# A change to a kernel

A Trainium2 kernel in raw Bass. Each change is traced through the code before it is run; then its result is given, and at the end why.

## The inputs

From the reference program:

~~~python
D_MODEL = 1024
BATCH = 1
SEQ = 512
DEPTH = 2
DEC_BATCH = 8
DEC_SEQ = 8
PAST_LEN = 1024
PAGE_SIZE = 128
HEAD_DIM = 64
MIX_WIDTH = D_MODEL
H_A = (MIX_WIDTH // 2) // HEAD_DIM
D_A = H_A * HEAD_DIM
D_B = MIX_WIDTH - D_A
G_B = 8
DG_B = D_B // G_B
H_C = (MIX_WIDTH // 2) // HEAD_DIM
D_C = H_C * HEAD_DIM
D_D = MIX_WIDTH - D_C
CHUNK = 128
QBLOCK = 128
CONV_W = 3
D_FF = 4 * D_MODEL
N_EVEN = (DEPTH + 1) // 2
N_ODD = DEPTH // 2
EPS = 1e-6
FORGET_BIAS = 2.0
EVEN_WIDTHS = (D_A, D_A, D_A, H_A, D_B, D_B)
ODD_WIDTHS = (D_C, D_C, D_C, D_D, D_D, D_D)
kernel_name = "fox_sgu_stickbreak_shortconv_decoder_step"
~~~

The reference program's inputs, by name, type and shape:

~~~text
x_prompt: float32 [1, 512, 1024]
x_sample: float32 [8, 8, 1024]
cache_fox_k: float32 [1, 80, 128, 8, 64]
cache_fox_v: float32 [1, 80, 128, 8, 64]
cache_fox_logf: float32 [1, 80, 128, 8]
cache_sb_k: float32 [1, 80, 128, 8, 64]
cache_sb_v: float32 [1, 80, 128, 8, 64]
state_conv: float32 [1, 8, 2, 512]
page_table: int32 [8, 8]
g_mix: float32 [2, 1024]
g_mlp: float32 [2, 1024]
g_final: float32 [1024]
w_up: float32 [2, 1024, 4096]
w_down: float32 [2, 4096, 1024]
w_in_even: float32 [1, 1024, 2568]
b_forget: float32 [1, 8]
sgu_g: float32 [1, 512]
sgu_b: float32 [1, 512]
w_spatial: float32 [1, 8, 128, 128]
b_spatial: float32 [1, 8, 128]
w_out_even: float32 [1, 1024, 1024]
w_in_odd: float32 [1, 1024, 3072]
conv_w: float32 [1, 3, 512]
w_out_odd: float32 [1, 1024, 1024]
~~~

## The kernel

This version passes the check below. Parts that the changes do not touch are left out, as marked.

~~~python
import concourse.bass as bass
from concourse import mybir
from contextlib import ExitStack
def trunk(nc, x_prompt, x_sample, cache_fox_k, cache_fox_v, cache_fox_logf, cache_sb_k, cache_sb_v, state_conv,
          page_table, g_mix, g_mlp, g_final, w_up, w_down, w_in_even, b_forget, sgu_g, sgu_b, w_spatial,
          b_spatial, w_out_even, w_in_odd, conv_w, w_out_odd,
          y_prompt, y_sample, p_fox_k, p_fox_v, p_fox_logf, p_sb_k, p_sb_v, p_conv,
          s_fox_k, s_fox_v, s_fox_logf, s_sb_k, s_sb_v, s_conv, s_sgu_v):
    F32, F32R, I32 = mybir.dt.float32, mybir.dt.float32r, mybir.dt.int32
    ALU, ACT, AX = mybir.AluOpType, mybir.ActivationFunctionType, mybir.AxisListType
    ds = bass.ds
    P = 128
    NP = x_prompt.shape[1]
    NB, NT = x_sample.shape[0], x_sample.shape[1]
    NS = NB * NT
# ... lines 16 to 19 left out
    TT = NP // P
    NH, HD = cache_fox_k.shape[3], cache_fox_k.shape[4]
    DA = NH * HD
    CT = DA // P
    POOL = cache_fox_k.shape[1]
    PG = page_table.shape[1]
# ... lines 26 to 29 left out
    NEG = -1e30
    HT = NH * NT
# ... lines 32 to 39 left out
    with ctx:
# ... lines 41 to 57 left out
        R = place("R", [P, T], F32)
        SQS = place("SQS", [P, T], F32)
        TMP = place("TMP", [P, 2, T], F32)
        ident = place("ident", [P, P], F32)
        ones = place("ones", [P, P], F32)
        ones_r = place("ones_r", [P, P], F32R)
        upto = place("upto", [P, P], F32)
        after = place("after", [P, P], F32)
        after_r = place("after_r", [P, P], F32R)
        before = place("before", [P, P], F32)
# ... lines 68 to 70 left out
        seq_before = place("seq_before", [NS, NB, NT], F32)
        seq_neg_causal = place("seq_neg_causal", [NS, NB, NT], F32)
        seq_neg_strict = place("seq_neg_strict", [NS, NB, NT], F32)
# ... lines 74 to 77 left out
        pages = place("pages", [1, NB * PG], I32)
# ... lines 79 to 85 left out
        D_past = place("D_past", [P, NB, PG, NH], F32)
# ... lines 87 to 94 left out
        KR = place("KR", [P, 4, DA], F32)
# ... lines 96 to 119 left out
        KTS = place("KTS", [P, 2, 4 * P], F32)
# ... lines 121 to 126 left out
        SC = 5 * 2 * P
        S_ = place("S_", [P, SC], F32)
        l_addr = at[0]
        L_ = place("L_", [P, SC], F32)
        MD = place("MD", [P, TT, P], F32R, l_addr)
# ... lines 132 to 136 left out
        RD = place("RD", [P, NP], F32)
        SS = place("SS", [P, (PG + 1) * HT], F32)
        SL = place("SL", [P, (PG + 1) * HT], F32)
        QB = place("QB", [P, CT, NB, 2, NT], F32)
        NBI = place("NBI", [NS, NB, NH, NT], F32)
        SUF = place("SUF", [P, PG, HT], F32, at[0] - 2048)
        OS = place("OS", [P, CT, NS], F32)
        B = [ctx.enter_context(nc.psum_tensor(f"B{i}", [P, 512], F32)) for i in range(4)]
        B4 = ctx.enter_context(nc.psum_tensor("B4", [P, 512], F32))
        B5 = ctx.enter_context(nc.psum_tensor("B5", [P, 512], F32))
        B6 = ctx.enter_context(nc.psum_tensor("B6", [P, 512], F32))
        B7 = ctx.enter_context(nc.psum_tensor("B7", [P, 512], F32))
        B = B + [B4, B5, B6, B7]
        OFF = [0, 512, 1024, 896]
        WID = [NP - P * j for j in range(TT)]
        def sc_bank(j, lo, n):
            o = OFF[j] + lo
            return B[o // 512][:, o % 512:o % 512 + n]
        S = {}
# ... lines 156 to 169 left out
        for L in range(2):
            sems(f"nat_turned{L}", f"nat_dve{L}", f"nat_act{L}", *[f"k_in{L}_{i}" for i in range(4)], f"v_in{L}",
                 f"k_turned{L}", f"kt_copied{L}", f"v_used{L}", f"prompt_av{L}",
                 f"dec_out{L}", f"q_block{L}")
        sems("os_high", "os_low", "qk_high", "qk_low", "v_high", "v_low", "o_high", "o_low", "scores", "shifted", "probs", "p_high", "p_low", "dec_shifted", "dec_probs", "dec_av", "prompt_out",
# ... lines 175 to 194 left out
        cache_k = [cache_fox_k, cache_sb_k]
# ... lines 196 to 210 left out
        def _(sp):
            sp.dma_start(XN[:, 0:TT, :], x_prompt[0].rearrange("(i p) d -> p i d", p=P)).then_inc(S["x_in"], 16)
            sp.dma_start(XN[0:NS, TT, :], x_sample.rearrange("b t d -> (b t) d")).then_inc(S["x_in"], 16)
            sp.dma_start(pages[0:1, :], page_table.rearrange("(o a) b -> o (a b)", o=1)).then_inc(S["pt_in"], 16)
            sp.dma_start(vec_rows[0:2 * KT, :], g_mix.rearrange("l (k p) -> (l k) p", p=P)).then_inc(S["vec_in"], 16)
            sp.dma_start(vec_rows[2 * KT:4 * KT, :], g_mlp.rearrange("l (k p) -> (l k) p", p=P)).then_inc(S["vec_in"], 16)
            sp.dma_start(vec_rows[4 * KT:5 * KT, :], g_final.rearrange("(k p) -> k p", p=P)).then_inc(S["vec_in"], 16)
            sp.dma_start(vec_rows[5 * KT:n_vec, :], conv_w[0].rearrange("w (k p) -> (w k) p", p=P)).then_inc(S["vec_in"], 16)
            sp.dma_start(bf[:, :], b_forget[0:1, :].partition_broadcast(P)).then_inc(S["small_in"], 16)
            sp.wait_ge(S["pt_in"], 16)
            for q in range(NB * PG):
                v = sp.value_load(pages[0:1, q:q + 1], min_val=0, max_val=POOL - 1)
                sp.dma_start(lf_raw[q:q + 1, :, :], cache_fox_logf[0][ds(v, 1)]).then_inc(S["lfp_in"], 16)
            def load_weights(view, col0):
                def body(g, i, u, more):
                    sp.wait_ge(S["w_low"], g + 1)
                    sp.dma_start(WR[u][:, :, :], view[:, :, ds(i * P + col0, P)]).then_inc(S[f"w_loaded{u}"], 16)
                return body
            for L in range(2):
                if L == 0:
                    sp.dma_start(WF[:, :, :], in_v[0][:, :, FCOL:FCOL + NH]).then_inc(S["wf_in"], 16)
                unit_loop(sp, load_weights(in_v[L], 0), G_IN[L], 3 * CT)
                unit_loop(sp, load_weights(in_v[L], FCOL + (NH if L == 0 else 0)), G_IN[L] + 3 * CT, n_b[L])
                if L == 0:
                    sp.wait_ge(S["lf_suffixed"], 1)
                    sp.wait_ge(S["d_past"], 1)
                    sp.dma_start(WSN[:, :, :], w_spatial[0].rearrange("g t s -> t g s")).then_inc(S["sgu_in"], 16)
                    sp.dma_start(g_row[:, :], sgu_g[0:1, :].partition_broadcast(P)).then_inc(S["sgu_in"], 16)
                    sp.dma_start(b_row[:, :], sgu_b[0:1, :].partition_broadcast(P)).then_inc(S["sgu_in"], 16)
# ... lines 240 to 251 stand in the diff
                            sp.wait_ge(S["sgu_out"], 4)
                        if j == 0:
                            sp.wait_ge(S[f"v_used{L}"], s + 1)
                        sp.dma_start(VR[:, j, :], cache_v[L][0][ds(v, 1)].rearrange("o p h d -> (o p) (h d)")
# ... lines 256 to 264 stand in the diff
                    view = up_v[L] if kind == "up" else dn_v[L][grp]
                    unit_loop(sp, load_weights(view, grp * DM if kind == "up" else 0), g, KT)
                    g += KT
            sp.wait_ge(S["stored"], N_STORES * 16)
            sp.wait_ge(S["stored_kn"], 4 * 16)
        @block.gpsimd
        def _(pool):
            g = nc.gpsimd
            for t in (ident, neg_causal, neg_strict, seq_neg_causal, seq_neg_strict, step_rep):
                g.memset(t[:], 0.0)
            for t in (ones, upto, after, before, seq_upto, seq_before, seq_same):
# ... lines 276 to 326 left out
        def _(act):
            A = nc.scalar.activation
            nc.scalar.preload_act_table_set("natural_log_exp_and_others")
            act.sem_inc(S["evac_act"], 2)
            def cut_high(g, u, in_loop=True):
# ... lines 332 to 335 left out
                A(WH[u][:], WR[u][:], ACT.Copy).then_inc(S["w_high"], 1)
            def next_high(g, i, u, more, g0):
# ... lines 338 to 340 left out
                it = i - u if isinstance(i, int) else None
                act.wait_ge(S[f"w_loaded{1 - u}"], loads_after(g, u))
                act.wait_ge(S["unit_done"], g + 1)
                A(WH[1 - u][:], WR[1 - u][:], ACT.Copy).then_inc(S["w_high"], 1)
            def loads_after(g, u):
                return (g - u) * 8 + (16 if u == 0 else 32)
            def evac_in(tile_of):
                def body(g, i, u, more):
                    next_high(g, i, u, more, 0)
                    act.wait_ge(S["unit_done"], g + 2)
                    A(tile_of(i)[:, 0:TH], B[2 * u][:, 0:TH], ACT.Copy).then_inc(S["evac_act"], 1)
                return body
            def evac_sq(g, i, u, more):
                next_high(g, i, u, more, 0)
                act.wait_ge(S["evac_dve"], g + 3)
                A(TMP[:, u, :], X[:, ds(i, 1), :], ACT.Square).then_inc(S["evac_act"], 1)
# ... lines 357 to 359 left out
            def evac_up(L, grp):
                m0 = L * FG * KT + grp * KT
                def body(g, i, u, more):
# ... lines 363 to 369 left out
                    A(ffH[grp % 2][:, ds(i, 1), :], TMP[:, u, :], ACT.Copy).then_inc(S["ff_high"], 1)
                return body
            def norm(z):
                act.wait_ge(S["rms_mean"], z + 1)
                A(R[:], R[:], ACT.Ln).then_inc(S["rms_ln"], 1)
                act.wait_ge(S["rms_ln"], z + 1)
                A(R[:], R[:], ACT.Exp, scale=-0.5).then_inc(S["rms_scale"], 1)
                for k in range(KT):
                    act.wait_ge(S["normed"], z * KT + k + 1)
                    if z < 4:
                        A(HH[:, k, :], TMP[:, k % 2, :], ACT.Copy).then_inc(S["norm_high"], 1)
            for k in range(KT):
# ... lines 382 to 384 left out
                A(TMP[:, k % 2, :], X[:, k, :], ACT.Square).then_inc(S["x_squared"], 1)
# ... lines 386 to 388 left out
            A(WFH[:], WF[:], ACT.Copy).then_inc(S["wf_high"], 1)
            act.wait_ge(S["lf_turned"], 1)
            A(lf_pos[:].rearrange("p h b j -> p (h b j)"), B7[:, :], ACT.Copy).then_inc(S["lf_copied"], 1)
            for L in range(2):
# ... lines 393 to 396 left out
                if L == 0:
                    act.wait_ge(S["f_biased"], 1)
                    A(LF[:, 1], LF[:, 0], ACT.Abs).then_inc(S["f_abs"], 1)
                    act.wait_ge(S["f_abs"], 1)
                    A(LF[:, 2], LF[:, 1], ACT.Exp, scale=-1.0).then_inc(S["f_exp"], 1)
                    act.wait_ge(S["f_exp"], 1)
                    A(LF[:, 1], LF[:, 2], ACT.Ln, bias=1.0).then_inc(S["f_ln"], 1)
                for n, (kind, i) in enumerate(NAT[L]):
                    if n % 2 == 1:
                        act.wait_ge(S[f"nat_turned{L}"], n + 1)
                        rows = P if i < TT else NS
                        A(nat_dst(kind, i), B[n % 4][0:rows, :], ACT.Copy).then_inc(S[f"nat_act{L}"], 1)
                if L == 0:
                    act.wait_ge(S["ln_var"], 1)
                    rstd = small[:, 50:50 + TT + 1]
                    A(rstd, rstd, ACT.Ln).then_inc(S["ln_scale"], 1)
                    act.wait_ge(S["ln_scale"], 1)
                    A(rstd, rstd, ACT.Exp, scale=-0.5).then_inc(S["ln_scale"], 1)
                name = "sgu" if L == 0 else "conv"
                for c in range(CT):
                    act.wait_ge(S[f"{name}_out"], c + 1)
                    A(HH[:, CT + c, :], TMP[:, c % 2, :], ACT.Copy).then_inc(S[f"{name}_high"], 1)
                n_nat_act = len(NAT[L]) // 2
                n_nat_dve = len(NAT[L]) - n_nat_act
                act.wait_ge(S[f"nat_dve{L}"], n_nat_dve)
                act.wait_ge(S[f"q_block{L}"], 1)
                def stage_qk(it):
                    A(qH[:], PA[:, ds(it, 1), 0:NP].rearrange("p o t -> p (o t)"), ACT.Copy, scale=QS)
# ... lines 425 to 431 stand in the diff
                def prompt_high(s):
                    act.wait_ge(S["probs"], s + (NB * L + 1))
                    act.wait_ge(S[f"prompt_av{L}"], s + 1)
                    A(PH[:], S_[:], ACT.Copy).then_inc(S["p_high"], 1)
                def sample_exp(s):
                    act.wait_ge(S["dec_shifted"], s + (NB * L + 1))
                    A(SS[:], SS[:], ACT.Exp).then_inc(S["dec_probs"], 1)
                ex = PG * HT
                def step(s, it, e, more):
                    if e == 0:
                        act.wait_ge(S[f"prompt_av{L}"], s + 1)
                        A(vH[:], VN[:, 0:TT, ds(it * P, P)], ACT.Copy).then_inc(S["v_high"], 1)
# ... lines 444 to 500 stand in the diff
                stage_qk(0)
                for j in range(PG):
                    copy_page(0, j)
                with act.Fori(0, CT - 1) as it:
                    for e in range(2):
                        step(it * 2 + e, it, e, True)
                for e in range(2):
                    step(NB - 2 + e, CT - 1, e, e == 0)
                act.wait_ge(S[f"dec_out{L}"], NB + 1)
                A(HH[:, 0:CT, NP:T], OS[:], ACT.Copy).then_inc(S["os_high"], 1)
# ... lines 511 to 520 left out
        def _(dve):
# ... lines 522 to 524 left out
            def cut_low(g, u):
                dve.wait_ge(S["w_high"], g + 1)
                V.tensor_tensor(WL[u][:], WR[u][:], WH[u][:].bitcast(F32), ALU.subtract).then_inc(S["w_low"], 1)
# ... lines 528 to 536 left out
            def evac_add(squares):
                def body(g, i, u, more):
# ... lines 539 to 544 left out
                    if squares:
                        dve.wait_ge(S["evac_act"], g + 3)
                        V.tensor_tensor(SQS[:], SQS[:], TMP[:, u, :], ALU.add).then_inc(S["sum_step"], 1)
                return body
            def evac_up(L, grp):
                m0 = L * FG * KT + grp * KT
                def body(g, i, u, more):
                    next_low(g, u, more)
                    dve.wait_ge(S["evac_act"], g + 3)
                    V.tensor_tensor(TMP[:, u, :], TMP[:, u, :], TMP[:, u, :], ALU.mult).then_inc(S["relu_squared"], 1)
                    dve.wait_ge(S["ff_high"], i + (m0 + 1))
                    V.tensor_tensor(ffL[grp % 2][:, ds(i, 1), :], TMP[:, u, :].unsqueeze(1),
                                    ffH[grp % 2][:, ds(i, 1), :].bitcast(F32), ALU.subtract).then_inc(S["evac_dve"], 1)
                return body
            def norm(z):
# ... lines 560 to 565 left out
                def scale(k):
                    gain = vec[:, NORM_G[z] + k:NORM_G[z] + k + 1]
                    dst = TMP[:, k % 2, :] if z < 4 else Y[:, k, :]
                    V.scalar_tensor_tensor(dst, X[:, k, :], gain, R[:], ALU.mult, ALU.mult).then_inc(S["normed"], 1)
                scale(0)
                for k in range(KT):
# ... lines 572 to 575 left out
                    if z < 4:
                        dve.wait_ge(S["norm_high"], z * KT + k + 1)
                        V.tensor_tensor(HL[:, k, :], TMP[:, k % 2, :], HH[:, k, :].bitcast(F32), ALU.subtract).then_inc(S["norm_low"], 1)
            dve.wait_ge(S["consts"], 1)
            V.tensor_copy(ones_r[:], ones[:])
            V.tensor_copy(after_r[:], after[:]).then_inc(S["ones_r_set"], 1)
            dve.wait_ge(S["vec_turned"], 1)
            V.tensor_copy(vec[:], B[6][:, 0:n_vec]).then_inc(S["vec_set"], 1)
            for k in range(KT):
                dve.wait_ge(S["x_turned"], k + 1)
                V.tensor_copy(X[:, k, 0:NP], B[2 * (k % 2)][:, :])
                V.tensor_copy(X[:, k, NP:T], B[2 * (k % 2) + 1][:, 0:NS]).then_inc(S["x_copied"], 1)
# ... lines 588 to 607 left out
            for L in range(2):
# ... lines 609 to 625 left out
                if L == 0:
# ... lines 627 to 672 left out
                    for c in range(CT):
# ... lines 674 to 677 left out
                        V.tensor_tensor(t[:, NP:T].rearrange("p (b t) -> p b t", t=NT),
                                        B[5][:, c * NS:(c + 1) * NS].rearrange("p (b t) -> p b t", t=NT),
                                        bs_row[:, c, 0:NT].unsqueeze(1).broadcast_to([P, NB, NT]), ALU.add).then_inc(S["sgu_step"], 1)
                        dve.wait_ge(S["sgu_step"], c + 1)
                        V.tensor_tensor(t, t, PB[:, c, :], ALU.mult).then_inc(S["sgu_out"], 1)
                        dve.wait_ge(S["sgu_high"], c + 1)
                        V.tensor_tensor(HL[:, CT + c, :], t, HH[:, CT + c, :].bitcast(F32), ALU.subtract).then_inc(S["sgu_low"], 1)
                    n_branch = CT
                else:
# ... lines 687 to 702 left out
                    for c in range(CT):
                        t = TMP[:, c % 2, :]
                        tp, ts = t[:, 0:NP], t[:, NP:T].rearrange("p (b t) -> p b t", t=NT)
                        for j in range(NCV):
                            w = vec[:, CONV_V + j * CT + c:CONV_V + j * CT + c + 1]
                            up, us = UE[:, c, j:j + NP], SE[:, c, :, j:j + NT]
                            if j == 0:
                                V.tensor_scalar(tp, up, w, None, ALU.mult)
                                V.tensor_scalar(ts, us, w, None, ALU.mult).then_inc(S["conv_step"], 1)
                            else:
                                V.scalar_tensor_tensor(tp, up, w, tp, ALU.mult, ALU.add)
                                V.scalar_tensor_tensor(ts, us, w, ts, ALU.mult, ALU.add).then_inc(S["conv_step"], 1)
                            n_cv += 1
                            dve.wait_ge(S["conv_step"], n_cv)
                        V.tensor_tensor(t, t, PB[:, c, :], ALU.mult).then_inc(S["conv_out"], 1)
                        dve.wait_ge(S["conv_high"], c + 1)
                        V.tensor_tensor(HL[:, CT + c, :], t, HH[:, CT + c, :].bitcast(F32), ALU.subtract).then_inc(S["conv_low"], 1)
# ... lines 720 to 733 left out
                if L == 0:
                    for b in range(NB):
                        last = V.tensor_tensor(NBI[:, b, :, :], seq_neg_causal[:, b, :].unsqueeze(1).broadcast_to([NS, NH, NT]),
                                               Fn_neg[:].unsqueeze(2).broadcast_to([NS, NH, NT]), ALU.add)
                    last.then_inc(S["nbi_set"], 1)
                    dve.wait_ge(S["nbi_set"], 1)
                ex = PG * HT
                flat1 = lambda t: t.rearrange("p o t -> p (o t)")
                def stage_qk(it):
                    dve.wait_ge(S["qk_high"], it + (CT * L + 1))
                    V.scalar_tensor_tensor(qL[:], flat1(PA[:, ds(it, 1), 0:NP]), QS, qH[:].bitcast(F32), ALU.mult, ALU.subtract)
                    V.tensor_tensor(kL[:], flat1(PA[:, ds(it + CT, 1), 0:NP]), kH[:].bitcast(F32), ALU.subtract).then_inc(S["qk_low"], 1)
                def fox_bias(s):
                    dve.wait_ge(S["scores"], s + 1)
                    for j in range(TT):
                        f = F_neg[:, j, ds(s, 1)]
                        last = V.scalar_tensor_tensor(S_[:, OFF[j]:OFF[j] + P], sc_bank(j, 0, P), f, neg_causal[:], ALU.add, ALU.add)
# ... lines 751 to 767 stand in the diff
                    dve.wait_ge(S["max_turned"], s + 1)
                    V.tensor_reduce(small[:, 0:TT], B[3][:, :].rearrange("p (i k) -> p i k", k=P), AX.X, ALU.max).then_inc(S["max_rows"], 1)
                    dve.wait_ge(S["max_rows"], s + 1)
                    V.tensor_tensor(MD[:], ident[:].unsqueeze(1).broadcast_to([P, TT, P]),
                                    small[:, 0:TT].unsqueeze(2).broadcast_to([P, TT, P]), ALU.mult).then_inc(S["max_diag"], 1)
                    dve.wait_ge(S["dec_max_turned"], s + 1)
                    V.tensor_reduce(small[0:HT, 8:9], B4[0:HT, 0:P], AX.X, ALU.max).then_inc(S["dec_max_rows"], 1)
                    dve.wait_ge(S["dec_max_rows"], s + 1)
                    V.tensor_scalar(MDD[:], ident[0:HT, 0:HT], small[0:HT, 8:9], None, ALU.mult).then_inc(S["dec_max_diag"], 1)
                    dve.wait_ge(S["max_spread"], s + 1)
                    for j in range(TT):
                        sj = S_[:, OFF[j]:OFF[j] + WID[j]]
                        last = V.tensor_tensor(sj, sj, B[3][:, j * P:NP], ALU.subtract)
                    last.then_inc(S["shifted"], 1)
                    dve.wait_ge(S["dec_max_spread"], s + 1)
# ... lines 783 to 804 stand in the diff
                        last = V.scalar_tensor_tensor(S_[:, o:o + n], B[o // 512][:, 0:n], 0.0, L_[:, o:o + n], ALU.min, ALU.subtract)
                    last.then_inc(S["sb_min"], 1)
                    dve.wait_ge(S["sb_min"], s + 1)
                    for o in range(0, SC, 512):
                        n = min(512, SC - o)
                        last = V.scalar_tensor_tensor(L_[:, o:o + n], B[o // 512][:, 0:n], 0.0, L_[:, o:o + n], ALU.max, ALU.add)
                    last.then_inc(S["sb_ls"], 1)
                    dve.wait_ge(S["sb_ls"], s + 1)
                    for j in range(TT):
                        d, l = S_[:, OFF[j]:OFF[j] + P], L_[:, OFF[j]:OFF[j] + P]
# ... lines 815 to 841 stand in the diff
                    if L == 0:
                        V.reciprocal(RD[:], B[3][:, :]).then_inc(S["rden"], 1)
                        dve.wait_ge(S["rden"], s + 1)
                        V.tensor_tensor(OT[r, :], B4[r, :], RD[r, :], ALU.mult).then_inc(S["prompt_out"], 1)
                    else:
                        V.tensor_copy(OT[r, :], B4[r, :]).then_inc(S["prompt_out"], 1)
# ... lines 848 to 859 stand in the diff
                        dst = OS[rf, :, ds(s * NT, NT)]
                        if L == 0:
                            last = V.tensor_tensor(dst, src, RD[rf, 0:HT].rearrange("p (c h t) -> p c h t", h=2, t=NT)[:, :, f, :], ALU.mult)
                        else:
# ... lines 864 to 873 stand in the diff
                for e in range(2):
                    step(NB - 2 + e, CT - 1, e, e == 0)
                dve.wait_ge(S["os_high"], L + 1)
                V.tensor_tensor(HL[:, 0:CT, NP:T], OS[:], HH[:, 0:CT, NP:T].bitcast(F32), ALU.subtract).then_inc(S["os_low"], 1)
                unit_loop(dve, evac_add(True), G_OUT[L], KT)
                norm(1 + 2 * L)
# ... lines 880 to 891 left out
        def _(pe):
            M = nc.tensor.matmul
            TR = nc.tensor.transpose
            pe.sem_inc(S["unit_done"], 1)
            for L in range(2):
                pe.sem_inc(S[f"k_turned{L}"], 4)
                pe.sem_inc(S[f"v_used{L}"], 1)
                pe.sem_inc(S[f"prompt_av{L}"], 1)
                pe.sem_inc(S[f"dec_out{L}"], 1)
# ... lines 901 to 919 left out
            TR(B[6][:, 0:n_vec], vec_rows[:], ident[0:n_vec, 0:n_vec]).then_inc(S["vec_turned"], 1)
            pe.wait_ge(S["x_in"], 32)
            for k in range(KT):
# ... lines 923 to 926 left out
                TR(B[2 * (k % 2) + 1][:, 0:NS], XN[0:NS, TT, k * P:(k + 1) * P], ident[0:NS, 0:NS]).then_inc(S["x_turned"], 1)
# ... lines 928 to 935 left out
            M(B[7][:, :], ones[:], flat(lf_suf), start=False, stop=True).then_inc(S["lf_tail"], 1)
            for L in range(2):
# ... lines 938 to 961 left out
                if L == 0:
# ... lines 963 to 973 left out
                    M(B[4][0:NS, 0:GB * NT], step_rep[:].rearrange("p b t -> p (b t)"), WST[0:NT, :, 0:NT], start=True, stop=True).then_inc(S["rep_done"], 1)
# ... lines 975 to 985 left out
                else:
                    pe.wait_ge(S["state_in"], 16)
                    for c in range(CT):
                        last = TR(B[4][:, c * 2 * NB:(c + 1) * 2 * NB], prev_n[0:2 * NB, c * P:(c + 1) * P], ident[0:2 * NB, 0:2 * NB])
                    last.then_inc(S["state_turned"], 1)
                    pe.wait_ge(S["tail_set"], 1)
                    for c in range(CT):
                        last = TR(B[5][0:2 + 2 * NB, c * P:(c + 1) * P], tail[:, c, :], ident[:])
                    last.then_inc(S["tail_turned"], 1)
                pe.wait_ge(S[f"q_block{L}"], 2)
                if L == 0:
                    pe.wait_ge(S["sgu_low"], CT)
# ... lines 998 to 1005 stand in the diff
                        M(B7[:, j * HT + c * 2 * NT:j * HT + (c + 1) * 2 * NT], KTS[:, j % 2, c * P:(c + 1) * P],
                          QB[:, c, ds(s, 1), :, :].rearrange("p o h t -> p (o h t)"), start=True, stop=True)
                def page(s, j, first):
# ... lines 1009 to 1019 stand in the diff
                        page_scores(s, j)
                def prompt_scores(s, e, it):
# ... lines 1022 to 1070 stand in the diff
                        for j in range(TT):
                            for n, x in enumerate((PH, PL)):
                                M(B[3][:, j * P:NP], ones_r[:], x[:, OFF[j]:OFF[j] + WID[j]], start=(j == 0 and n == 0), stop=(j == TT - 1 and n == 1))
                    for j in range(TT):
# ... lines 1075 to 1084 stand in the diff
                        for j in range(PG):
                            last = M(av_s[:, o:o + 2 * NT], VR[:, j, c * P:(c + 1) * P], SS[:, j * HT + o:j * HT + o + 2 * NT], start=(j == 0), stop=False)
                        if c == CT - 1:
# ... lines 1088 to 1098 stand in the diff
                for e in range(2):
                    step(NB - 2 + e, CT - 1, e, e == 0)
                pe.wait_ge(S["o_low"], CT * (L + 1))
                pe.wait_ge(S["os_low"], L + 1)
                unit_loop(pe, unit(HH, HL), G_OUT[L], KT)
                rms(1 + 2 * L, "sum_step", (2 * L + 1) * KT)
                pe.wait_ge(S["norm_low"], (2 * L + 2) * KT)
# ... lines 1106 to 1116 left out
            for k in range(KT):
# ... lines 1118 to 1122 left out
                TR(B[2 * (k % 2) + 1][0:NS, 0:P], Y[:, k, NP:T], ident[:]).then_inc(S["y_turned"], 1)
# ... lines 1124 to 1145 left out
~~~

## The check

Each version is built for the chip and then run in the instruction-level simulator with its race detector on. The run must end, and the outputs must be finite and agree with the reference within bounds. A version can fail by a data race, a semaphore race, a deadlock, NaN or inf, wrong values, a read of memory that it has not written, or a refusal by the build. The simulator fills memory that was never written with NaN and refuses most reads of bytes that still belong to an earlier tile.

## Change 1, to the kernel above

~~~diff
--- before.py
+++ after.py
@@ -240,12 +240,12 @@
                     for g in range(GB):
                         sp.dma_start(bs_row[HD * (g % 2):HD * (g % 2) + HD, g // 2, :],
                                      b_spatial[0, g:g + 1, :].partition_broadcast(HD)).then_inc(S["sgu_in"], 16)
-                def load_pages(s, first_wait):
-                    for j in range(PG):
-                        v = sp.value_load(pages[0:1, ds(s * PG + j, 1)], min_val=0, max_val=POOL - 1)
-                        sp.wait_ge(S[f"k_turned{L}"], s * PG + (j + 1))
-                        sp.dma_start(KR[:, j % 4, :], cache_k[L][0][ds(v, 1)].rearrange("o p h d -> (o p) (h d)")
-                                     ).then_inc(S[f"k_in{L}_{j % 4}"], 16)
+                def load_k(s, j):
+                    v = sp.value_load(pages[0:1, ds(s * PG + j, 1)], min_val=0, max_val=POOL - 1)
+                    sp.wait_ge(S[f"k_turned{L}"], s * PG + (j + 1))
+                    sp.dma_start(KR[:, j % 4, :], cache_k[L][0][ds(v, 1)].rearrange("o p h d -> (o p) (h d)")
+                                 ).then_inc(S[f"k_in{L}_{j % 4}"], 16)
+                def load_v(s, first_wait):
                     for j in range(PG):
                         v = sp.value_load(pages[0:1, ds(s * PG + j, 1)], min_val=0, max_val=POOL - 1)
                         if j == 0 and first_wait:
@@ -256,9 +256,18 @@
                                      ).then_inc(S[f"v_in{L}"], 16)
                 for u in range(2):
                     load_weights(out_v[L], 0)(G_OUT[L] + u, u, u, True)
-                load_pages(0, L == 0)
-                with sp.Fori(1, NB) as s:
-                    load_pages(s, False)
+                for j in range(PG + 4):
+                    load_k(j // PG, j % PG)
+                load_v(0, L == 0)
+                with sp.Fori(1, NB - 1) as s:
+                    for j in range(4, PG):
+                        load_k(s, j)
+                    for j in range(4):
+                        load_k(s + 1, j)
+                    load_v(s, False)
+                for j in range(4, PG):
+                    load_k(NB - 1, j)
+                load_v(NB - 1, False)
                 unit_loop(sp, load_weights(out_v[L], 2 * P), G_OUT[L] + 2, KT - 2)
                 g = G_MLP[L]
                 for kind, grp in MLP_ORDER:
@@ -425,7 +434,7 @@
                     A(kH[:], PA[:, ds(it + CT, 1), 0:NP].rearrange("p o t -> p (o t)"), ACT.Copy).then_inc(S["qk_high"], 1)
                 def copy_page(s, j):
                     act.wait_ge(S[f"k_turned{L}"], s * PG + (j + 5))
-                    A(KTS[:, j % 2, :], B[5 + j % 2][:, :], ACT.Copy).then_inc(S[f"kt_copied{L}"], 1)
+                    A(KTS[:, j % 2, :], B[6 - j % 2][:, :], ACT.Copy).then_inc(S[f"kt_copied{L}"], 1)
                 def prompt_exp(s):
                     act.wait_ge(S["shifted"], s + (NB * L + 1))
                     A(S_[:], S_[:], ACT.Exp).then_inc(S["probs"], 1)
@@ -444,57 +453,47 @@
                     if e == 1 and more:
                         act.wait_ge(S["scores"], s + (NB * L + 1))
                         stage_qk(it + 1)
+                    def copy_pages(*js):
+                        for j in js if more else ():
+                            copy_page(s + 1, j)
                     if L == 0:
-                        for j in range(5 if more else 0):
-                            copy_page(s + 1, j)
+                        copy_pages(0, 1, 2)
                         prompt_exp(s)
-                        if more:
-                            copy_page(s + 1, 5)
+                        copy_pages(3)
                         prompt_high(s)
-                        if more:
-                            copy_page(s + 1, 6)
+                        copy_pages(4, 5)
                         sample_exp(s)
-                        if more:
-                            copy_page(s + 1, 7)
+                        copy_pages(6, 7)
                     else:
                         act.wait_ge(S["scores"], s + (NB * L + 1))
+                        for o in range(0, SC, 512):
+                            n = min(512, SC - o)
+                            last = A(L_[:, o:o + n], B[o // 512][:, 0:n], ACT.Abs)
+                        last.then_inc(S["sb_abs"], 1)
+                        act.wait_ge(S["sb_abs"], s + 1)
+                        A(L_[:], L_[:], ACT.Exp, scale=-1.0).then_inc(S["sb_exp"], 1)
+                        act.wait_ge(S["sb_exp"], s + 1)
+                        A(L_[:], L_[:], ACT.Ln, bias=1.0).then_inc(S["sb_ln"], 1)
+                        act.wait_ge(S["dec_av"], s + ((NB + 1) * L + 1))
+                        act.wait_ge(S["dec_out1"], s + 1)
                         A(SL[:, 0:ex], B7[:, :], ACT.Abs)
-                        A(SL[0:NS, ex:], B4[0:NS, HT:2 * HT], ACT.Abs).then_inc(S["dsb_abs"], 1)
+                        A(SL[0:NS, ex:], B5[0:NS, 0:HT], ACT.Abs).then_inc(S["dsb_abs"], 1)
                         act.wait_ge(S["dsb_abs"], s + 1)
                         A(SL[:, 0:ex], SL[:, 0:ex], ACT.Exp, scale=-1.0)
                         A(SL[0:NS, ex:], SL[0:NS, ex:], ACT.Exp, scale=-1.0).then_inc(S["dsb_exp"], 1)
                         act.wait_ge(S["dsb_exp"], s + 1)
                         A(SL[:, 0:ex], SL[:, 0:ex], ACT.Ln, bias=1.0)
                         A(SL[0:NS, ex:], SL[0:NS, ex:], ACT.Ln, bias=1.0).then_inc(S["dsb_ln"], 1)
-                        if more:
-                            copy_page(s + 1, 0)
-                        for o in range(0, SC, 512):
-                            n = min(512, SC - o)
-                            last = A(L_[:, o:o + n], B[o // 512][:, 0:n], ACT.Abs)
-                        last.then_inc(S["sb_abs"], 1)
-                        if more:
-                            copy_page(s + 1, 1)
-                        act.wait_ge(S["sb_abs"], s + 1)
-                        A(L_[:], L_[:], ACT.Exp, scale=-1.0).then_inc(S["sb_exp"], 1)
-                        if more:
-                            copy_page(s + 1, 2)
-                        act.wait_ge(S["sb_exp"], s + 1)
-                        A(L_[:], L_[:], ACT.Ln, bias=1.0).then_inc(S["sb_ln"], 1)
-                        if more:
-                            copy_page(s + 1, 3)
                         act.wait_ge(S["sb_sp"], s + 1)
                         act.wait_ge(S["prompt_av1"], s + 1)
                         A(PH[:], L_[:], ACT.Copy).then_inc(S["sp_high"], 1)
-                        if more:
-                            copy_page(s + 1, 4)
+                        copy_pages(0, 1)
+                        prompt_exp(s)
+                        copy_pages(2)
+                        prompt_high(s)
+                        copy_pages(3)
                         sample_exp(s)
-                        if more:
-                            copy_page(s + 1, 5)
-                            copy_page(s + 1, 6)
-                        prompt_exp(s)
-                        if more:
-                            copy_page(s + 1, 7)
-                        prompt_high(s)
+                        copy_pages(4, 5, 6, 7)
                     if e == 1:
                         act.wait_ge(S["prompt_out"], s + (NB * L + 1))
                         A(HH[:, ds(it, 1), 0:NP].rearrange("p o t -> p (o t)"), OT[:], ACT.Copy).then_inc(S["o_high"], 1)
@@ -751,17 +750,19 @@
                         if WID[j] > P:
                             last = V.tensor_scalar(S_[:, OFF[j] + P:OFF[j] + WID[j]], sc_bank(j, P, WID[j] - P), f, None, ALU.add)
                     last.then_inc(S["biased"], 1)
-                    V.memset(SS[NS:P, ex:], NEG)
-                    V.tensor_tensor(SS[:, 0:ex].rearrange("p (n t) -> p n t", t=NT), B7[:, :].rearrange("p (n t) -> p n t", t=NT),
-                                    D_past[:, ds(s, 1), :, :].rearrange("p o j h -> p (o j h)").unsqueeze(2).broadcast_to([P, PG * NH, NT]), ALU.add)
-                    V.tensor_tensor(SS[0:NS, ex:ex + HT], B[2][0:NS, 256:256 + HT], NBI[:, ds(s, 1), :, :].rearrange("p o h t -> p (o h t)"),
-                                    ALU.add).then_inc(S["dec_biased"], 1)
                     dve.wait_ge(S["biased"], s + 1)
                     V.tensor_tensor(MX[:], S_[:, P:NP], S_[:, OFF[1]:OFF[1] + WID[1]], ALU.max).then_inc(S["max_step"], 1)
                     for j in range(2, TT):
                         dve.wait_ge(S["max_step"], s * (TT - 1) + (j - 1))
                         m = MX[:, (j - 1) * P:]
                         V.tensor_tensor(m, m, S_[:, OFF[j]:OFF[j] + WID[j]], ALU.max).then_inc(S["max_step"], 1)
+                def fox_sample_bias(s):
+                    dve.wait_ge(S["dec_av"], s + 1)
+                    V.memset(SS[NS:P, ex:], NEG)
+                    V.tensor_tensor(SS[:, 0:ex].rearrange("p (n t) -> p n t", t=NT), B7[:, :].rearrange("p (n t) -> p n t", t=NT),
+                                    D_past[:, ds(s, 1), :, :].rearrange("p o j h -> p (o j h)").unsqueeze(2).broadcast_to([P, PG * NH, NT]), ALU.add)
+                    V.tensor_tensor(SS[0:NS, ex:ex + HT], B5[0:NS, 0:HT], NBI[:, ds(s, 1), :, :].rearrange("p o h t -> p (o h t)"),
+                                    ALU.add).then_inc(S["dec_biased"], 1)
                     dve.wait_ge(S["dec_biased"], s + 1)
                     V.tensor_reduce(RD[:, 0:HT], SS[:].rearrange("p (j n) -> p n j", n=HT), AX.X, ALU.max).then_inc(S["dec_max_part"], 1)
                 def fox_shift(s):
@@ -783,22 +784,6 @@
                     V.tensor_tensor(SS[:].rearrange("p (j n) -> p j n", n=HT), SS[:].rearrange("p (j n) -> p j n", n=HT),
                                     B4[:, P:P + HT].unsqueeze(1).broadcast_to([P, PG + 1, HT]), ALU.subtract).then_inc(S["dec_shifted"], 1)
                 def sb_weights(s):
-                    dve.wait_ge(S["dsb_ln"], s + 1)
-                    V.memset(SS[NS:P, ex:], NEG)
-                    V.scalar_tensor_tensor(SS[:, 0:ex], B7[:, :], 0.0, SL[:, 0:ex], ALU.min, ALU.subtract)
-                    V.scalar_tensor_tensor(SS[0:NS, ex:], B4[0:NS, HT:2 * HT], 0.0, SL[0:NS, ex:], ALU.min, ALU.subtract).then_inc(S["dsb_min"], 1)
-                    dve.wait_ge(S["dsb_min"], s + 1)
-                    V.scalar_tensor_tensor(SL[:, 0:ex], B7[:, :], 0.0, SL[:, 0:ex], ALU.max, ALU.add)
-                    V.scalar_tensor_tensor(SL[0:NS, ex:], B4[0:NS, HT:2 * HT], 0.0, SL[0:NS, ex:], ALU.max, ALU.add).then_inc(S["dsb_sp"], 1)
-                    dve.wait_ge(S["dsb_sp"], s + 1)
-                    h3 = lambda t: t[0:NS, ex:].rearrange("p (h t) -> p h t", t=NT)
-                    V.tensor_tensor(h3(SL), h3(SL), seq_before[:, ds(s, 1), :].broadcast_to([NS, NH, NT]), ALU.mult)
-                    V.tensor_tensor(h3(SS), h3(SS), seq_neg_strict[:, ds(s, 1), :].broadcast_to([NS, NH, NT]), ALU.add).then_inc(S["dsb_masked"], 1)
-                    dve.wait_ge(S["dsb_masked"], s + 1)
-                    V.tensor_copy(SUF[:, PG - 1, :], SL[:, ex:]).then_inc(S["dec_suffix"], 1)
-                    for j in range(PG - 2, -1, -1):
-                        dve.wait_ge(S["dec_suffix"], s * PG + (PG - 1 - j))
-                        V.tensor_tensor(SUF[:, j, :], SUF[:, j + 1, :], SL[:, (j + 1) * HT:(j + 2) * HT], ALU.add).then_inc(S["dec_suffix"], 1)
                     dve.wait_ge(S["sb_ln"], s + 1)
                     for o in range(0, SC, 512):
                         n = min(512, SC - o)
@@ -815,27 +800,43 @@
                         V.tensor_tensor(d, d, neg_strict[:], ALU.add)
                         last = V.tensor_tensor(l, l, before[:], ALU.mult)
                     last.then_inc(S["sb_sp"], 1)
-                    dve.wait_ge(S["dec_cum"], s + 1)
-                    V.tensor_tensor(SS[:, 0:ex], SS[:, 0:ex], B[3][:, :], ALU.subtract)
-                    V.tensor_tensor(SS[0:NS, ex:], SS[0:NS, ex:], B4[0:NS, 0:HT], ALU.subtract).then_inc(S["dec_shifted"], 1)
+                    dve.wait_ge(S["dsb_ln"], s + 1)
+                    V.memset(SS[NS:P, ex:], NEG)
+                    V.scalar_tensor_tensor(SS[:, 0:ex], B7[:, :], 0.0, SL[:, 0:ex], ALU.min, ALU.subtract)
+                    V.scalar_tensor_tensor(SS[0:NS, ex:], B5[0:NS, 0:HT], 0.0, SL[0:NS, ex:], ALU.min, ALU.subtract).then_inc(S["dsb_min"], 1)
+                    dve.wait_ge(S["dsb_min"], s + 1)
+                    V.scalar_tensor_tensor(SL[:, 0:ex], B7[:, :], 0.0, SL[:, 0:ex], ALU.max, ALU.add)
+                    V.scalar_tensor_tensor(SL[0:NS, ex:], B5[0:NS, 0:HT], 0.0, SL[0:NS, ex:], ALU.max, ALU.add).then_inc(S["dsb_sp"], 1)
                     dve.wait_ge(S["sp_high"], s + 1)
                     V.tensor_tensor(PL[:], L_[:], PH[:].bitcast(F32), ALU.subtract).then_inc(S["sp_low"], 1)
+                    dve.wait_ge(S["dsb_sp"], s + 1)
+                    h3 = lambda t: t[0:NS, ex:].rearrange("p (h t) -> p h t", t=NT)
+                    V.tensor_tensor(h3(SL), h3(SL), seq_before[:, ds(s, 1), :].broadcast_to([NS, NH, NT]), ALU.mult)
+                    V.tensor_tensor(h3(SS), h3(SS), seq_neg_strict[:, ds(s, 1), :].broadcast_to([NS, NH, NT]), ALU.add).then_inc(S["dsb_masked"], 1)
+                    dve.wait_ge(S["dsb_masked"], s + 1)
+                    V.tensor_copy(SUF[:, PG - 1, :], SL[:, ex:]).then_inc(S["dec_suffix"], 1)
+                    for j in range(PG - 2, -1, -1):
+                        dve.wait_ge(S["dec_suffix"], s * PG + (PG - 1 - j))
+                        V.tensor_tensor(SUF[:, j, :], SUF[:, j + 1, :], SL[:, (j + 1) * HT:(j + 2) * HT], ALU.add).then_inc(S["dec_suffix"], 1)
                     dve.wait_ge(S["cum"], s + 1)
                     for o in range(0, SC, 512):
                         n = min(512, SC - o)
                         last = V.tensor_tensor(S_[:, o:o + n], S_[:, o:o + n], B[o // 512][:, 0:n], ALU.subtract)
                     last.then_inc(S["shifted"], 1)
+                    dve.wait_ge(S["dec_cum"], s + 1)
+                    V.tensor_tensor(SS[:, 0:ex], SS[:, 0:ex], B[3][:, :], ALU.subtract)
+                    V.tensor_tensor(SS[0:NS, ex:], SS[0:NS, ex:], B4[0:NS, 0:HT], ALU.subtract).then_inc(S["dec_shifted"], 1)
                 def step(s, it, e, more):
                     r = slice(HD * e, HD * e + HD)
+                    if L == 0:
+                        fox_shift(s)
+                    else:
+                        sb_weights(s)
                     if e == 0:
                         dve.wait_ge(S["v_high"], it + (CT * L + 1))
                         V.tensor_tensor(vL[:], VN[:, 0:TT, ds(it * P, P)], vH[:].bitcast(F32), ALU.subtract).then_inc(S["v_low"], 1)
                     if e == 1 and more:
                         stage_qk(it + 1)
-                    if L == 0:
-                        fox_shift(s)
-                    else:
-                        sb_weights(s)
                     dve.wait_ge(S["p_high"], s + (NB * L + 1))
                     V.tensor_tensor(PL[:], S_[:], PH[:].bitcast(F32), ALU.subtract).then_inc(S["p_low"], 1)
                     dve.wait_ge(S[f"prompt_av{L}"], s + 2)
@@ -848,12 +849,14 @@
                     if e == 1:
                         dve.wait_ge(S["o_high"], it + (CT * L + 1))
                         V.tensor_tensor(flat1(HL[:, ds(it, 1), 0:NP]), OT[:], flat1(HH[:, ds(it, 1), 0:NP]).bitcast(F32), ALU.subtract).then_inc(S["o_low"], 1)
-                    dve.wait_ge(S["dec_av"], s + (NB * L + 1))
+                    if L == 0 and more:
+                        fox_bias(s + 1)
+                    dve.wait_ge(S["dec_av"], s + ((NB + 1) * L + 2))
                     if L == 0:
                         dve.wait_ge(S["prompt_out"], s + 1)
-                        V.reciprocal(RD[:, 0:HT], B[2][:, 320:320 + HT]).then_inc(S["dec_rden"], 1)
+                        V.reciprocal(RD[:, 0:HT], B5[:, 2 * HT:3 * HT]).then_inc(S["dec_rden"], 1)
                         dve.wait_ge(S["dec_rden"], s + 1)
-                    av = B[2][:, 384:384 + HT] if L == 0 else B[3][:, 0:HT]
+                    av = B5[:, HT:2 * HT]
                     for f in range(2):
                         rf = slice(HD * f, HD * f + HD)
                         src = av[rf].rearrange("p (c h t) -> p c h t", h=2, t=NT)[:, :, f, :]
@@ -864,10 +867,11 @@
                             last = V.tensor_copy(dst, src)
                     last.then_inc(S[f"dec_out{L}"], 1)
                     if L == 0 and more:
-                        fox_bias(s + 1)
+                        fox_sample_bias(s + 1)
                 stage_qk(0)
                 if L == 0:
                     fox_bias(0)
+                    fox_sample_bias(0)
                 with dve.Fori(0, CT - 1) as it:
                     for e in range(2):
                         step(it * 2 + e, it, e, True)
@@ -998,8 +1002,7 @@
                 else:
                     pe.wait_ge(S["conv_low"], CT)
                 ex = PG * HT
-                new_s = B[2][0:NS, 256:256 + HT] if L == 0 else B4[0:NS, HT:2 * HT]
-                av_s = B[2][:, 384:384 + HT] if L == 0 else B[3][:, 0:HT]
+                new_s, av_s, den_s = B5[0:NS, 0:HT], B5[:, HT:2 * HT], B5[:, 2 * HT:3 * HT]
                 def page_scores(s, j):
                     pe.wait_ge(S[f"kt_copied{L}"], s * PG + (j + 1))
                     for c in range(CT):
@@ -1009,11 +1012,11 @@
                     pe.wait_ge(S[f"k_in{L}_{j % 4}"], s * (16 * PG // 4) + 16 * (j // 4 + 1))
                     if j >= 2:
                         pe.wait_ge(S[f"kt_copied{L}"], s * PG + (j - 1))
-                    for c in range(CT):
-                        last = TR(B[5 + j % 2][:, c * P:(c + 1) * P], KR[:, j % 4, c * P:(c + 1) * P], ident[:])
-                    last.then_inc(S[f"k_turned{L}"], 1)
                     if j == 1 and not first:
                         pe.wait_ge(S["dec_biased" if L == 0 else "dsb_sp"], s)
+                    for c in range(CT):
+                        last = TR(B[6 - j % 2][:, c * P:(c + 1) * P], KR[:, j % 4, c * P:(c + 1) * P], ident[:])
+                    last.then_inc(S[f"k_turned{L}"], 1)
                     if j >= 1:
                         page_scores(s, j - 1)
                     if j == PG - 1:
@@ -1022,49 +1025,50 @@
                     r = slice(HD * e, HD * e + HD)
                     if e == 0:
                         pe.wait_ge(S["qk_low"], it + (CT * L + 1))
-                    for j in (0, 1, 3, 2):
-                        if j == 2:
-                            pe.wait_ge(S[f"dec_out{L}"], s + 1)
+                    for j in range(TT):
                         for n, (a, b) in enumerate(((kH, qH), (kH, qL), (kL, qH))):
-                            M(sc_bank(j, 0, WID[j]), a[r, j * P:(j + 1) * P], b[r, j * P:NP], start=(n == 0), stop=(n == 2))
+                            last = M(sc_bank(j, 0, WID[j]), a[r, j * P:(j + 1) * P], b[r, j * P:NP], start=(n == 0), stop=(n == 2))
+                    last.then_inc(S["scores"], 1)
+                def new_scores(s):
                     for c in range(CT):
                         last = M(new_s[:, c * 2 * NT:(c + 1) * 2 * NT], PA[:, CT + c, NP:T],
                                  QB[:, c, ds(s, 1), :, :].rearrange("p o h t -> p (o h t)"), start=True, stop=True)
-                    last.then_inc(S["scores"], 1)
+                    return last
                 def step(s, it, e, more):
-                    for j in range(3 if more else 0):
-                        page(s + 1, j, False)
+                    def pages_after(*js):
+                        for j in js if more else ():
+                            page(s + 1, j, False)
                     if L == 0:
                         pe.wait_ge(S["max_step"], s * (TT - 1) + (TT - 1))
                         for i in range(TT):
                             src = S_[:, 0:P] if i == 0 else MX[:, (i - 1) * P:i * P]
                             last = TR(B[3][:, i * P:(i + 1) * P], src, ident[:])
                         last.then_inc(S["max_turned"], 1)
+                        pages_after(0)
+                        pe.wait_ge(S["max_diag"], s + 1)
+                        M(B[3][:, :], ones_r[:], MD[:].rearrange("p i q -> p (i q)"), start=True, stop=True).then_inc(S["max_spread"], 1)
+                        pages_after(1)
                         pe.wait_ge(S["dec_max_part"], s + 1)
                         TR(B4[:, 0:P], RD[:, 0:P], ident[:]).then_inc(S["dec_max_turned"], 1)
-                    else:
-                        pe.wait_ge(S["dec_suffix"], s * PG + PG)
-                        M(B[3][:, :], after[:], SL[:, 0:ex], start=True, stop=False)
-                        M(B[3][:, :], ones[:], SUF[:].rearrange("p j n -> p (j n)"), start=False, stop=True)
-                        M(B4[0:NS, 0:HT], after[0:NS, 0:NS], SL[0:NS, ex:ex + HT], start=True, stop=True).then_inc(S["dec_cum"], 1)
-                    for j in range(3, 5 if more else 0):
-                        page(s + 1, j, False)
-                    if L == 0:
-                        pe.wait_ge(S["max_diag"], s + 1)
-                        M(B[3][:, :], ones_r[:], MD[:].rearrange("p i q -> p (i q)"), start=True, stop=True).then_inc(S["max_spread"], 1)
+                        pages_after(2, 3)
                         pe.wait_ge(S["dec_max_diag"], s + 1)
                         M(B4[:, P:P + HT], ones_r[0:HT, :], MDD[:], start=True, stop=True).then_inc(S["dec_max_spread"], 1)
+                        pages_after(4, 5, 6, 7)
                     else:
                         pe.wait_ge(S["sp_low"], s + 1)
-                        for j in (0, 1, 3, 2):
+                        for j in range(TT):
                             for jj in range(j, TT):
                                 d = (jj - j) * P
                                 for n, x in enumerate((PH, PL)):
                                     last = M(sc_bank(j, d, WID[jj]), (after_r if jj == j else ones_r)[:], x[:, OFF[jj]:OFF[jj] + WID[jj]],
                                              start=(jj == j and n == 0), stop=(jj == TT - 1 and n == 1))
                         last.then_inc(S["cum"], 1)
-                    for j in range(5, PG if more else 0):
-                        page(s + 1, j, False)
+                        pages_after(0, 1)
+                        pe.wait_ge(S["dec_suffix"], s * PG + PG)
+                        M(B[3][:, :], after[:], SL[:, 0:ex], start=True, stop=False)
+                        M(B[3][:, :], ones[:], SUF[:].rearrange("p j n -> p (j n)"), start=False, stop=True)
+                        M(B4[0:NS, 0:HT], after[0:NS, 0:NS], SL[0:NS, ex:ex + HT], start=True, stop=True).then_inc(S["dec_cum"], 1)
+                        pages_after(2, 3, 4, 5, 6, 7)
                     pe.wait_ge(S["v_low"], it + (CT * L + 1))
                     pe.wait_ge(S["p_low"], s + (NB * L + 1))
                     if L == 0:
@@ -1075,10 +1079,13 @@
                         for n, (a, b) in enumerate(((vH, PH), (vH, PL), (vL, PH))):
                             last = M(B4[:, j * P:NP], a[:, j, :], b[:, OFF[j]:OFF[j] + WID[j]], start=(j == 0 and n == 0), stop=(j == TT - 1 and n == 2))
                     last.then_inc(S[f"prompt_av{L}"], 1)
+                    if more:
+                        prompt_scores(s + 1, 1 - e, it + e)
+                        new_scores(s + 1)
                     pe.wait_ge(S["dec_probs"], s + (NB * L + 1))
                     if L == 0:
                         for j in range(PG + 1):
-                            M(B[2][:, 320:320 + HT], ones[:], SS[:, j * HT:(j + 1) * HT], start=(j == 0), stop=(j == PG))
+                            M(den_s, ones[:], SS[:, j * HT:(j + 1) * HT], start=(j == 0), stop=(j == PG))
                     pe.wait_ge(S[f"v_in{L}"], s * (16 * PG) + 16 * PG)
                     for c in range(CT):
                         o = c * 2 * NT
@@ -1088,11 +1095,10 @@
                             last.then_inc(S[f"v_used{L}"], 1)
                         last = M(av_s[:, o:o + 2 * NT], VN[0:NS, TT, c * P:(c + 1) * P], SS[0:NS, ex + o:ex + o + 2 * NT], start=False, stop=True)
                     last.then_inc(S["dec_av"], 1)
-                    if more:
-                        prompt_scores(s + 1, 1 - e, it + e)
                 for j in range(PG):
                     page(0, j, True)
                 prompt_scores(0, 0, 0)
+                new_scores(0).then_inc(S["dec_av"], 1)
                 with pe.Fori(0, CT - 1) as it:
                     for e in range(2):
                         step(it * 2 + e, it, e, True)
~~~

### Trace

1. Hunks in order.
- SP: `load_pages` splits into `load_k` and `load_v`; K pages run four further ahead. Touches KR slots, VR, k_in, k_turned, v_used.
- ACT `copy_page`: reads `B[6 - j % 2]`, so even pages use B6 and odd pages B5.
- ACT `step`: copies spread differently; in L=1 the prompt chain precedes the sample chain, with new waits on dec_av and dec_out1; new scores read from B5.
- DVE: `fox_sample_bias` split from `fox_bias`; `sb_weights` reordered; vL and `stage_qk` placed after the softmax part; dec_av thresholds shifted; av and den read from B5.
- PE: new_s, av_s, den_s at B5 columns 0:64, 64:128, 128:192; the page 1 wait moves before its transposes; the dec_out wait is gone; page and score order changes; `new_scores` is separate, and its first call increments dec_av.

2. SP indices, NB=8, PG=8, n=s*8+j. `load_k` waits `k_turned >= n+1`, and PE adds 4 at start, so load n needs pages up to n-4 turned: exactly the slot's previous user. The prologue loads n=0..11; the last four need pages 4..7, which PE turns with no V dependency. Loop s=1 loads 12..15, then 16..19; s=6 loads 52..55, then 56..59; the tail loads 60..63. Each is loaded once. Slot counts: page (s,j) waits `s*32+16*(j//4+1)`, and slot reload n+4 is gated on page n turned, so no two loads share an unfinished count.

3. Can SP block on V while PE needs K? After K 16..19, `load_v(1)` needs v_used 2, from PE step 0. Step 0 needs K 8..15 and V(0), both already issued. Step 1 needs K 16..19 (issued) and 20..23, issued after V(1), whose wait step 0 meets. The tail has the same form. No cycle.

4. B5 now has three kinds of use. Page 1 of s+1 overwrites it in step s. Are new scores(s) and av(s-1) read by then? `pe.wait_ge(S["dec_biased" if L == 0 else "dsb_sp"], s)` is called with s+1 and precedes the transposes. In L=0 dec_biased(s) follows dec_out(s-1) on DVE's FIFO queue, and includes the B5 read. In L=1 `dsb_sp` ends the B5 reads, and ACT's came before through dsb_ln. Closed.

5. `new_scores(s+1)` writes B5 after page 7, also in B5. Page 7 calls `page_scores(s, 7)`, waiting kt_copied for all eight, so ACT's copy is finished. den and av then use other columns of the bank. Their start flags clear bits, not data, by the Trainium skill's PSUM page; each new-score group is already closed, and the den group and each c group of av close before the next starts. Values survive.

6. Does a reader touch B5 while PE writes den or av? Counts: `new_scores(0)` makes dec_av 1, and step s makes it s+2. `fox_sample_bias(s)` waits s+1: step s-1's av is finished, with new_scores(s) ahead of it. DVE's output wait is `s + ((NB+1)*L + 2)`: L=0, s=0 gives 2, s=7 gives 9. L=1 starts at 9, its first score gives 10, and ACT's s=0 wait is 10. The output wait at s=7 is 18. All agree.

7. In L=1 ACT and DVE both read B5, and reads against reads collide. ACT waits `dec_out1 >= s+1`, with PE's initial 1, so DVE's output(s-1) has ended; DVE's next B5 read follows `dsb_ln`. At s=0 only PE's increment can satisfy the wait, since DVE's first is causally later. No conflict or ambiguous wait.

8. The final step, more=False, has no page wait. PE writes den only after dec_probs(7), which follows DVE's bias read and output(6). Out-projection waits os_low, behind dec_out 9. Good.

9. B0..B2: scores occupy B0, B1[0:384], B2[0:256], B1[384:512]. Order j=0,1,2,3 closes group 1 before group 3 clears B1's bits. The removed dec_out wait guarded B2 sample data in layer 0, now absent. `prompt_scores(s+1)` follows p_low(s), after DVE's reads of `S_` and `cum`.

10. B3 and B4. L=0: max transposes wait max_step(s), now issued after prompt_out(s-1). B4's transpose waits dec_max_part; AV waits p_low, behind `dec_shifted`. L=1: dec_cum waits dec_suffix, after the previous outputs on DVE. DVE reads B3/B4 before p_low, hence before `av` overwrites B4.

11. Early `fox_bias(s+1)` writes S_ and MX before dec_av(s). It never touches RD, which the sample output still needs; `fox_sample_bias` rewrites RD later.

12. Deadlock walk, L=0. PE: max transposes, page 0, spread, page 1, sample transpose, pages 2-3, sample spread, 4-7. ACT copies 0,1,2 before exp. Page 2 needs only DVE's existing dec_max_part. Page 3 scores page 2, available. Page 4 scores page 3, which follows exp; `shifted` needs only max_spread and dec_max_turned, both passed. Copies 4,5 need p_high, ready; copy 6 needs dec_shifted, whose spread precedes page 4. No loop.

13. L=1: sp_high is issued before any copy, so sp_low and cum proceed. Page 1's dsb_sp precedes DVE's sp_high wait. dec_suffix follows sp_low without needing PE. exp needs cum; copy 2 follows and serves page 3; sample_exp needs dec_cum, issued before page 2. `ACT` waiting dec_av(s-1) needs its own earlier sample_exp only. Clear.

14. Reused SBUF. ACT overwrites SL after dec_av, hence after PE's dec_cum reads. L_ is rewritten after scores(s), which follow DVE's p_low(s-1). PH for probabilities follows shifted, hence cum. PL is rewritten after cum. vL and qL moved later, but PE still waits v_low and qk_low. KTS: page j's turn follows scores j-2, so each copy may overwrite its slot. B7 is rewritten only after page 1's wait.

15. Operands: `V.scalar_tensor_tensor(SS[0:NS, ex:], B5[0:NS, 0:HT], ...)` has one PSUM input, fp32; widths 64 match. Left-out lines hold the first users of B5 and B6 in layer 0; both banks were already written at once by the initial pages. The initialisation of RD's upper columns and SL's lower partitions is also left out, and the diff shifts neither.

16. No fault found. The riskiest new access is page 1's transpose over B5, closed by the dec_biased/dsb_sp wait now standing ahead of it. Forecast: the version should pass.

Verdict before the run: it passes the check (chance of passing: 88 in 100).

### Result

The version passed the check.

## Why change 1 passed

A near version failed with a data race:

~~~text
PsumBankConflict: PSUM bank conflict (core 0): DVE READ(B5) and the earlier Activation READ(B5) both use PSUM bank 5, partitions 0-31, and nothing orders them: the earlier instruction is Activation instruction #486 and engine DVE is only synchronized with Activation instructions through #477.
Prior Instruction I-4459 : ACT Activation out=[dt.float32@SL_131_set+512:[[576, 64], [1, 64]]] in=[dt.float32@B5_set:[[512, 64], [1, 64]], 0, 1, 0] func=ActivationFunctionType.Abs  update:S[dsb_abs]++1
Current Instruction I-6505 : DVE TensorCopy out=[dt.float32@OS_135_set:R[DVE_tmp_6506][[256, 64], [64, 4], [1, 8]]] in=[dt.float32@B5_set+64:[[512, 64], [16, 4], [1, 8]]] 
~~~

From that version to this one:

~~~diff
--- before.py
+++ after.py
@@ -476,4 +476,5 @@
                         A(L_[:], L_[:], ACT.Ln, bias=1.0).then_inc(S["sb_ln"], 1)
                         act.wait_ge(S["dec_av"], s + ((NB + 1) * L + 1))
+                        act.wait_ge(S["dec_out1"], s + 1)
                         A(SL[:, 0:ex], B7[:, :], ACT.Abs)
                         A(SL[0:NS, ex:], B5[0:NS, 0:HT], ACT.Abs).then_inc(S["dsb_abs"], 1)
~~~

The weakest place is layer 1, where new scores and the sample output now share B5. ACT reads `B5[0:NS, 0:HT]` for step s while DVE may still be copying `av = B5[:, HT:2 * HT]` for step s-1. Both engines are released by the same PE increment: ACT's `dec_av` threshold for s equals DVE's output threshold for s-1. That wait orders each reader after PE, but not the readers against each other. `act.wait_ge(S["dec_out1"], s + 1)` does: with PE's initial 1, it needs the DVE output of s-1 to be finished. In the other direction, DVE reaches its next B5 read only after `dsb_ln`.

The near version lacks only that line. Its message names the pair: an ACT Abs that updates `dsb_abs` (I-4459) and a DVE TensorCopy from `B5_set+64` into OS (I-6505), on partitions 0-31, unordered. The columns are disjoint, but the PSUM page counts read against read on one bank and quadrant as a collision. The change had also removed PE's `dec_out` wait before the scores, which formerly put the ACT reads behind the previous output. In layer 0 DVE reads both the new scores and the sample output, so this pair does not arise there.

On a chip. No chip run of this version is shown, and a pass in the simulator leaves that open.

The trace in hindsight. Step 7 decided it: it names the exact pair of the near failure and the wait that closes it.

Step 12 is false in "Page 2 needs only DVE's existing dec_max_part": page 2 waits `k_in` and `kt_copied`; `dec_max_part` gates the B4 transpose before it.

Step 13 is false in "needs its own earlier sample_exp only": `dec_av` of s-1 also follows PE's waits on `p_low` and `v_in`, among others. Step 13 also never walks the `dec_out1` wait; DVE's output of s-1 precedes `sb_weights(s)`, so no cycle forms.

Step 15 rests on left-out lines for RD's and SL's initialisation; the pass settles that doubt for the simulator only.

To carry over. When two results move into one PSUM bank, check every pair of reading engines, disjoint columns included. A shared wait on the producer does not order its two readers, and a removed wait may have done so.
